# Two-layer modulated trunk with feed-forward blocks, attention, RWKV and convolution

A Trainium2 kernel in Tile, and a series of changes to it. Each change is traced through the code, then its result is given.

Each layer runs a feed-forward block, a mixing block (attention, two RWKV halves, a short convolution) and a second feed-forward block, with the residual in eight tiles `h` of 128 by 512. The large weight products split weights and activations into a high and a low F32R part, and the feed-forward products are rearranged through the sums `P1`, `P2`, `T3` and `T4`. The 128 modulation columns that are not made at the start come from `ada_dot`: `load` fetches a row into an entry of `bufs`, and `dot` takes planned entries strictly in order, only when the caller's pair number matches. Waits between engines and DMAs follow from recorded reads and writes of tiles; `issue_after` adds order on one engine, and sections under `HAND` keep the vector and scalar engines in code order.

## The inputs

The reference program's inputs, by name, type and shape:

~~~text
x: float32 [1, 512, 1024]
c: float32 [1, 1024]
w_ada: float32 [2, 1024, 9216]
b_ada: float32 [2, 9216]
g_ffn1: float32 [2, 1024]
w_ffn1_in: float32 [2, 1024, 5632]
w_ffn1_out: float32 [2, 2816, 1024]
g_mix: float32 [2, 1024]
w_mix_in: float32 [2, 1024, 2560]
w_mix_out: float32 [2, 1024, 1024]
att_q_gain: float32 [2, 64]
att_k_gain: float32 [2, 64]
att_sinks: float32 [2, 8]
rwkv_mu: float32 [2, 1024]
rwkv_w0: float32 [2, 256]
rwkv_w_w2: float32 [2, 64, 256]
rwkv_a0: float32 [2, 256]
rwkv_a_w2: float32 [2, 64, 256]
rwkv_g_w2: float32 [2, 128, 256]
rwkv_k_k: float32 [2, 256]
rwkv_k_a: float32 [2, 256]
rwkv_r_k: float32 [2, 4, 64]
rwkv_gn_w: float32 [2, 256]
rwkv_gn_b: float32 [2, 256]
conv_w: float32 [2, 3, 256]
g_ffn2: float32 [2, 1024]
w_ffn2_in: float32 [2, 1024, 5632]
w_ffn2_out: float32 [2, 2816, 1024]
~~~

## The kernel

This version passes the check below. Parts that the changes do not touch are left out, as marked.

~~~python
import math
from contextlib import ExitStack, contextmanager, nullcontext
import concourse.bass as bass
import concourse.tile as tile
from concourse import mybir
from concourse._compat import with_exitstack
F32 = mybir.dt.float32
F32R = mybir.dt.float32r
I32 = mybir.dt.int32
AF = mybir.ActivationFunctionType
ALU = mybir.AluOpType
AXL = mybir.AxisListType
ORDER = mybir.DependencyInfo(mybir.DependencyClass.Sync, mybir.DependencyReason.DATA)
P = 128
D = 1024
T = 512
L = 2
KD = D // P
FF = 2816
NF = FF // P
EPS = 1e-6
GN_EPS = 64e-5
NB = T // P
CH = 64
NC = T // CH
HB = math.exp(-0.5) / 2
BASE = 16
QE = False
TILES = ("key", "value", "q0", "q1", "q2", "q3", "lo", "k0", "r0", "v0", "c0", "u0", "o0", "k1", "r1", "v1", "gate", "c1", "u1", "o1")
STEPS = ("c0","w1","S00","x0","w1","C00","x1","c1","w1",4,"q0","q1",4,"q2","q3","D01","x2","x3","T0",4,"q4","q5","D02","x4","x5",4,"q6","q7",2,"T1",2,"u","D03","v","x6","x7","D11",2,"r","S10",1,"a0","a1","C10",1,"n0","n1","a2","l0","a3","l1","n2","n3",2,"S12","a4","l2","a5","l3",2,"C12","S13","n4","n5","a6","l4","a7","l5",2,"C13","n6","n7",1,"l6","l7",1)
PAD = 26
GAP = 448
GROUPS = ((0, 12), (12, 22))
DOTS = {
    (0, 0): {0: (0, 1, 2), 1: (3, 4, 5, 6, 7, 0, 1, 2), 2: (0, 1, 2, 3, 0), 4: (0, 1, 2, 3), 5: (4, 5, 6, 7), 6: (4, 5, 6, 7), 7: (4, 5, 6, 7), 8: (5, 6, 7), 9: (6, 7), 10: (7,)},
    (0, 6): {2: (0, 1, 2, 3), 3: (4, 5, 6, 7), 4: (2, 3, 4, 5), 5: (6, 7, 2, 3), 6: (5, 6, 7, 4), 7: (5, 6, 7, 4), 8: (5, 6, 7), 9: (6, 7), 10: (7,)},
    (1, 6): {2: (0, 1), 3: (4, 5), 4: (2, 3), 5: (6, 7)},
}
DOTS[1, 0] = DOTS[0, 6]
MIX_DOTS = ("q1", "q2", "q3", "root", "root", "lo", "lo", "k0", "r0", "v0", "c0")
RWKV_WORK, ATT_WORK, FILL_WORK = 29.8, 15.2, 129.6
def _columns(spec):
    cols, n = {}, 0
    for name, w in spec:
        cols[name] = (n, n + w)
        n += w
    return cols, n
PAR, NPAR = _columns((
# ... lines 49 to 52 left out
CON, NCON = _columns((
# ... lines 54 to 57 left out
def trunk_kernel(ctx, tc, ins, out, layers=L, phases=("ffn1", "mix", "ffn2")):
    nc = tc.nc
    PSUM = bass.MemoryType.PSUM
    const = ctx.enter_context(tc.tile_pool(name="const", bufs=1))
    small_ = ctx.enter_context(tc.tile_pool(name="small", bufs=2))
    hp_ = ctx.enter_context(tc.tile_pool(name="hres", bufs=1))
    wp = ctx.enter_context(tc.tile_pool(name="wp", bufs=3))
    hn0 = ctx.enter_context(tc.tile_pool(name="hn0", bufs=2))
    hnp = ctx.enter_context(tc.tile_pool(name="hnp", bufs=2 * KD - 2))
    hnp.tile([P, GAP // 4], F32, name="gap", tag="gap", bufs=1)
    sp = ctx.enter_context(tc.tile_pool(name="sp", bufs=2))
    ps = ctx.enter_context(tc.tile_pool(name="ps", bufs=4, space=PSUM))
    dram = ctx.enter_context(tc.tile_pool(name="dram", bufs=1, space=bass.MemoryType.DRAM))
    tt, stt, ts = nc.vector.tensor_tensor, nc.vector.scalar_tensor_tensor, nc.vector.tensor_scalar
    act, mm = nc.scalar.activation, nc.tensor.matmul
    def E(name="e", dt=F32):
        return sp.tile([P, T], dt, name=name, tag="e", bufs=4)
    BANKS = ("mm", "r0", "r1", "x")
    turn = [0]
    def psum(shape, name, tag="x"):
        return ps.tile(shape, F32, name=name, tag=tag, bufs=2)
    def psmm(tags=("mm",)):
        turn[0] += 1
        return psum([P, T], "ps_mm", tags[turn[0] % len(tags)])
    def mm3(acc, w, k, x, sl, start, stop):
        wH, wL, xH, xL = w[0][:, k], w[1][:, k], x[0][:, sl], x[1][:, sl]
        mm(acc, wH, xH, start=start, stop=False)
        mm(acc, wH, xL, start=False, stop=False)
        mm(acc, wL, xH, start=False, stop=stop)
    def mm6(acc, w, k, x, start, stop):
        for n, (a, b) in enumerate(((0, 0), (0, 1), (1, 0))):
            for sl in HALVES:
                mm(acc[:, sl], w[a][:, k], x[b][:, sl], start=start and n == 0 and sl is HALVES[0], stop=stop and n == 2, skip_group_check=True)
    def split(hi, lo, src):
        nc.scalar.copy(hi, src)
        return nc.vector.tensor_sub(lo, src, hi.bitcast(F32))
    def rows_of(k, names):
        pool = hnp if k else hn0
        return tuple(pool.tile([P, T], F32R, name=n, tag="hn") for n in names)
    ALL = slice(0, T)
    HALVES = (slice(0, T // 2), slice(T // 2, T))
    rows = (slice(0, CH), slice(CH, P))
    cT = const.tile([P, KD], F32, name="cT")
    nc.sync.dma_start(cT, ins["cT"])
    con = const.tile([P, NCON], F32, name="con")
    nc.sync.dma_start(con[:, :P], ins["con"][:, :P])
    h = [hp_.tile([P, T], F32, name=f"h{i}") for i in range(KD)]
    par = const.tile([P, L, NPAR], F32, name="par")
    nc.sync.dma_start(par, ins["par"])
    const.tile([P, PAD], F32, name="pad")
    cact = const.tile([P, KD], F32, name="cact")
    act(cact, cT, AF.Silu)
    ones_f = sp.tile([P, P], F32, name="ones_f", tag="e", bufs=4)
    nc.vector.memset(ones_f, 1.0)
    ones_r = const.tile([P, P], F32R, name="ones_r")
    nc.scalar.copy(ones_r, ones_f)
    ones = ones_r.bitcast(F32)
    zero = const.tile([P, CH], F32, name="zero")
    nc.vector.memset(zero, 0.0)
    part = const.tile([P, 1], F32, name="part")
    nc.vector.memset(part, 1.0 / 32)
    vals = {}
    for name, v in (("eps", EPS), ("eps64", 64 * EPS), ("gneps", GN_EPS), ("nhb", -HB)):
        t = const.tile([P, 1], F32, name=f"v_{name}")
        nc.vector.memset(t, v)
        vals[name] = t
    def prm(l, name):
        a, b = PAR[name]
        return par[:, l, a:b]
    def cst(name):
        a, b = CON[name]
        return con[:, a:b]
    def rep(name, n):
        a = cst(name)
        return a.unsqueeze(1).to_broadcast([P, n, a.shape[1]])
    def rep2(name, n):
        a = cst(name)
        return a.unsqueeze(1).unsqueeze(1).to_broadcast([P, 2, n, a.shape[1]])
    mod = {}
    todo = [(l, i, k) for l in range(layers) for i in range(9) for k in range(KD)][2 * KD :]
    def ada_dot(out_, w, crep):
        stt(w, w, 1.0, crep, ALU.mult, ALU.mult, accum_out=out_)
    silu_c = []
    def ada_plan(plan, bufs, crow):
# ... lines 142 to 144 left out
        def load(p):
            for n in range(done[0], len(last)):
                q, b, (l, i, k) = last[n]
                if n in rows or q > p + 1 or any(last[m][1] == b for m in range(done[0], n)):
                    continue
                rows[n] = bufs[b]
                nc.gpsimd.dma_start(bufs[b], ins["wadaT"][l, i, k])
        def dot(p, behind=None):
            n = done[0]
            if n == len(last) or last[n][0] != p:
                return
            l, i, k = last[n][2]
            if (l, i) not in mod:
                mod[l, i] = const.tile([P, KD], F32, name=f"mod{l}_{i}")
            k0 = begun.setdefault((l, i), k)
            with tc.issue_after(behind.ins) if behind else nullcontext():
                ada_dot(mod[l, i][:, k : k + 1], rows[n], crow[0])
                if k == KD - 1 or n == len(last) - 1:
                    v = mod[l, i][:, k0 : k + 1]
                    tt(v, v, prm(l, "b_ada")[:, i * KD + k0 : i * KD + k + 1], ALU.add)
            done[0] += 1
            load(p)
        return load, dot
    def new_ss():
        return sp.tile([P, T], F32, name="ss", tag="ss")
# ... lines 170 to 177 left out
    def square(i, sl):
        sq = E("sq")[:, sl]
        act(sq, h[i][:, sl], AF.Square)
        return sq
    def norm(l, g, ish, isc, ss, whole_=False):
        hn = [rows_of(k, ("hnH", "hnL")) for k in range(KD)]
        gm = small_.tile([P, KD], F32, name="gmod", tag="gmod")
        rstd = {}
        def scale(ks=slice(0, KD)):
            stt(gm[:, ks], mod[l, isc][:, ks], 1.0, prm(l, g)[:, ks], ALU.add, ALU.mult)
        def stats(sl, sq=None):
            pt = psum([P, 2], "ps_ss")
            parts = [x for x in (ss[:, sl], sq) if x is not None]
            for b in range(2):
                for x in parts:
                    mm(pt[:, b : b + 1], x[:, b * P : (b + 1) * P], ones[:, :1], start=x is parts[0], stop=x is parts[-1])
            r = E("rstd")[:, :2]
            act(r, pt, AF.Sqrt, bias=vals["eps"], scale=1.0 / D)
            nc.vector.reciprocal(r, r)
            rstd[sl.start] = r
        def spread(sl):
            r, pt = rstd[sl.start], psum([P, T // 2], "ps_rstd", "r0" if sl.start and not whole_ else "x")
            for b in range(2):
                mm(pt[:, b * P : (b + 1) * P], r[:, b : b + 1].to_broadcast([P, P]), cst("ident"), start=True, stop=True)
            rstd[sl.start] = pt
        queue = []
        def apply(sl, ks):
            for i in ks:
                a, sh = hn[i][0][:, sl], mod[l, ish][:, i : i + 1]
                t = E("hn_t")[:, : T // 2]
                stt(t, h[i][:, sl], gm[:, i : i + 1], rstd[sl.start], ALU.mult, ALU.mult)
                queue.append((i, sl, t, sh, act(a, t, AF.Identity, bias=sh)))
                if len(queue) > 1:
                    low()
        def low():
            i, sl, t, sh, a = queue.pop(0)
            return a, stt(hn[i][1][:, sl], t, sh, hn[i][0][:, sl].bitcast(F32), ALU.add, ALU.subtract)
        return hn, scale, stats, spread, apply, low
    loads = []
    lows = [None]
    lead = [HALVES]
    def load_w(src, n=KD, raw=None, pair=None, here=False, parts=False):
        w = raw or wp.tile([P, KD, P], F32, name="wraw", tag="wraw", bufs=2)
        wH, wL = pair or (wp.tile([P, KD, P], F32R, name=x, tag=x, bufs=4) for x in ("wH", "wL"))
        if not here:
            loads.append(nc.sync.dma_start(w[:, :n], src))
        if parts:
            nc.scalar.copy(wH, w)
            return wH, wL, lambda: nc.vector.tensor_sub(wL, w, wH.bitcast(F32))
        lows[0] = split(wH[:, :n], wL[:, :n], w[:, :n])
        return wH, wL
    @contextmanager
    def behind_all(marks):
        with ExitStack() as stack:
            for m in marks:
                stack.enter_context(tc.issue_after(m.ins))
            yield
    def projector(srcs, hn, tags, pts=None, ahead=0, ready=None):
        ws, marks = ready or ([], ())
        def fetch(n):
            with behind_all(marks):
                ws.extend(load_w(s) for s in srcs[len(ws) : n])
        if pts is None:
            pts = [psum([P, T], "ps_mm", tag) for tag in ("mm", "mm", "r1")]
            first_, second_ = lead[0]
            lead[0] = HALVES
            for sl in (first_, second_):
                for k in range(KD):
                    for w, pt in zip(ws, pts):
                        mm3(pt[:, sl], w, k, hn[k], sl, k == 0 and sl is first_, k == KD - 1 and sl is second_)
                    yield
        else:
            ws.extend(None for _ in pts)
            fetch(len(pts) + 2)
        n0 = len(pts)
        fetch(n0 + ahead)
        yield from pts
        for n in range(n0, len(srcs)):
            fetch(n + 1 + ahead)
            w = ws[n]
            pt = psum([P, T], "ps_mm", "r0") if n == n0 == 3 else psmm(tags)
            for k in range(KD):
                mm6(pt, w, k, hn[k], k == 0, k == KD - 1)
                yield
            yield pt
    def residual(pt, i, gate, ss, sl=ALL):
        done = stt(h[i][:, sl], pt, gate[:, i : i + 1], h[i][:, sl], ALU.mult, ALU.add)
        add_ss(ss, i, sl)
        return done
    def last_residual(pt, i, gate, ss, sl):
        residual(pt, i, gate, None, sl)
        return None if ss is None else square(i, sl)
    HAND = {mybir.EngineType.DVE, mybir.EngineType.Activation}
    def close(tiles, gate, ss, steps, raws):
        stats, spread, apply, low, ahead = steps
        lo_, hi_ = HALVES
        def run(pt, seq, sl, first, at=()):
            for n, (w, k, x) in enumerate(seq):
                mm3(pt, w, k, x, sl, first and n == 0, n == len(seq) - 1)
                for m, f in at:
                    if m == n:
                        f()
        def half(i, pt, sl):
            return last_residual(pt, i, gate, ss, sl)
        def into_ss(sq, sl):
            if sq is not None:
                tt(ss[:, sl], ss[:, sl], sq, ALU.add)
        def bank():
            return psmm(BANKS[1:3])[:, : T // 2]
        with tc.manual_schedule(engines=HAND):
            for n, (i, pt, rest, seq) in enumerate(tiles):
                first = pt is None
                pt = bank() if first else pt[:, : T // 2]
                run(pt, rest, lo_, first)
                sq = half(i, pt, lo_)
                if not n:
                    into_ss(sq, lo_)
                    low_part = ahead(2, raws[0], parts=True)
            low_part()
            (i, _, _, seq), (i2, _, _, seq2) = tiles
            pt = bank()
            run(pt, seq, hi_, True, ((4, lambda: stats(lo_, sq)), (7, lambda: spread(lo_))))
            apply(lo_, range(2))
            sq = half(i, pt, hi_)
            apply(lo_, range(2, 4))
            into_ss(sq, hi_)
            pt = bank()
            run(pt, seq2, hi_, True)
            sq = half(i2, pt, hi_)
            apply(lo_, range(4, 6))
            stats(hi_, sq)
            apply(lo_, range(6, KD))
            spread(hi_)
            apply(hi_, range(4))
            ahead(3, raws[1])
            apply(hi_, range(4, KD))
            return low()
    def ffn(l, w_in, w_pair, w_s, hn, im, ss, upcoming, then, ready, first=None, late=None):
        H2 = T // 2
        NP = NF // 2
        NU = (NP + 1) // 2
        lo_, hi_ = HALVES
        with tc.tile_pool(name="act", bufs=1) as ap_:
            com = {n: tuple(ap_.tile([P, 4, H2], F32R, name=x, tag="com", bufs=8) for x in ("comH", "comL")) for n in ("P1", "P2", "T3", "T4")}
            ap_.tile([P, (512 - GAP) // 4], F32, name="gap", tag="gap")
            R = [ap_.tile([P, 2, 2, T], F32, name="raw", tag="raw", bufs=NU) for _ in range(NU)]
            spare = [R[-2][:, 0], R[-2][:, 1], R[-1][:, 0], R[-1][:, 1]]
            flat = lambda x: x.rearrange("p i t -> p (i t)")
            n_first = 4 if first else 2
            tiles = (t for t in projector([w_in[l, j, g] for j in range(2 * n_first) for g in range(2)], hn, BANKS[:3], first, 1, ready) if t is not None)
            waiting, done, after, low = [], [None], [None], [None]
            def queue_behind(*marks):
                return behind_all([m for m in marks if m])
            def hl(w):
                pair = tuple(wp.tile([P, KD, P], F32R, name=x, tag=x, bufs=4) for x in ("wH", "wL"))
                low[0] = split(*pair, w)
                return pair
            order = {}
            def raw(src, tag=None, name=None, after_=None):
                w = (ap_.tile if tag else wp.tile)([P, KD, P], F32, name=tag or "wraw", tag=tag or "wraw", bufs=1 if tag else 2)
                with queue_behind(after[0], order.get(after_)):
                    order[name] = nc.sync.dma_start(w, src)
                return w
            def corner(X):
                return tt(X[:, 0, hi_], X[:, 1, hi_], X[:, 0, hi_], ALU.subtract)
            sums = {}
            def whole(n):
                for m, k in enumerate((2 * n, 2 * n + 4)):
                    for i in range(2):
                        tt(spare[2 * n + m][:, i], *(t.bitcast(F32) for t in hn[k + i]), ALU.add)
            def combine(name):
                tags = {"P1": "third", "P2": "sum1", "T3": "third"} if first else {"P1": "crep", "P2": "sum1", "T3": "crep"}
                q = sums["P2"] if name == "T4" else ap_.tile([P, 4, H2], F32, name="q", tag=tags[name], bufs=1)
                sums[name] = q
                for n in range(2):
                    x1, x2, y = spare[2 * n], spare[2 * n + 1], q[:, 2 * n : 2 * n + 2]
                    if name == "P1":
                        tt(y, x1[:, :, lo_], x1[:, :, hi_], ALU.subtract)
                    elif name == "P2":
                        stt(y, x2[:, :, hi_], -1.0, sums["P1"][:, 2 * n : 2 * n + 2], ALU.mult, ALU.subtract)
                    elif name == "T3":
                        tt(y, x2[:, :, hi_], x1[:, :, hi_], ALU.subtract)
                    else:
                        stt(y, y, -1.0, x2[:, :, lo_], ALU.mult, ALU.subtract)
                split(*com[name], q)
            P1, P2, T3, T4 = ([tuple(t[:, k] for t in com[n]) for k in range(4)] for n in ("P1", "P2", "T3", "T4"))
            B11, B21, B22 = ([tuple(t[:, sl] for t in hn[k0 + k]) for k in range(4)] for k0, sl in ((0, lo_), (4, lo_), (4, hi_)))
            def prod(pt, w, x, start, parts=(0, 1)):
                for i in parts:
                    for k in range(4):
# ... lines 368 to 376 left out
            def begin_rows():
                crow.append(ap_.tile([P, D], F32, name="crow", tag="crep", bufs=1))
                nc.sync.dma_start(crow[0], silu_c[0])
            def dots(behind, p):
                dot_(p, behind)
            def pair_in(p):
                load_rows(p)
                A = lambda g, kh: w_pair[l, p, g, kh]
                turns = ("r0", "r1") if p % 2 else ("r1", "r0")
                pD, pF, pG = (psum([P, 2, H2], n, t) for n, t in zip(("ps_d", "ps_f", "ps_g"), ("mm",) + turns))
                X = R[p // 2][:, p % 2]
                half_ = lambda n: E(n).rearrange("p (i t) -> p i t", i=2)
                alone, second_ = p == n_first == 2, p == n_first + 1 == 3
                S = raw(A(1, 0), ("sum0", "sum1")[p % 2], after_="a00")
                nc.gpsimd.dma_start(S, A(1, 1), accum_op=ALU.add)
                with queue_behind(order["s2"] if second_ else None):
                    S_ = hl(S)
# ... lines 394 to 444 left out
                dots(mark, p)
                def rest(between=None):
                    prod(pD, hl(raw(A(1, 1))), T4, False)
                    if between:
                        between()
                    return tt(X[:, :, lo_], gate, pD, ALU.mult)
                waiting.append(rest)
            S_, chain, ready_ = {}, {}, {}
            def queued(eng, *args, **kw):
                with queue_behind(chain.get(eng)):
                    chain[eng] = eng.dma_start(*args, **kw)
            def sum_of(u):
                n, src = 4 * size[u], [w_s[l, 1, kh, :, tall[u]].rearrange("p k m c -> p (k m) c") for kh in range(2)]
                if u < 5:
                    S_[u] = ap_.tile([P, KD, P], F32, name="sum", tag=("sum1", "third", "crep", "first", "sum0")[u], bufs=1)
                else:
                    S_[u] = hnp.tile([P, 4, P], F32, name="rowk", tag="hn")
# ... lines 462 to 464 left out
            def out_product(rest):
                cg = small_.tile([P, KD], F32, name="cg", tag="cg")
# ... lines 467 to 470 left out
                def block(ks, mh, kh):
                    return w_s[l, mh, kh, :, ks].rearrange("p k m c -> p (k m) c")
                def row_tile(k):
                    return (hn0 if k < 2 else hnp).tile([P, 4, P], F32, name="rowk", tag="hn")
                def load(name, u):
# ... lines 476 to 485 left out
                    elif name == "Y" and u < 4:
                        w = wp.tile([P, KD, P], F32, name="wraw", tag="wraw", bufs=2)
# ... lines 488 to 495 left out
                    elif name == "W":
                        early[u] = wp.tile([P, KD, P], F32, name="wraw", tag="wraw", bufs=2) if u != 2 else flat(spare[3]).rearrange("p (k c) -> p k c", c=P)
# ... lines 498 to 505 left out
                    if name == "A1":
                        pool, tag, bufs = (ap_, "com", 8) if u in (2, 3) else (wp, "wraw", 2)
                        w = pool.tile([P, KD, P], F32, name="wraw", tag=tag, bufs=bufs)
                        queued(nc.sync, w[:, :n], block(tall[u], 0, 1))
                    elif name == "A3":
                        if u < 5:
                            w = ap_.tile([P, KD, P], F32, name="sum", tag=("sum1", "third", "crep", "first", "sum0")[u], bufs=1)
                        else:
                            w = hnp.tile([P, 4, P], F32, name="rowk", tag="hn")
# ... lines 515 to 524 left out
                def weights(name, u):
                    if name == "A3" and u > 1:
                        w = ap_.tile([P, 2, KD, P], F32R, name="wHL", tag="raw", bufs=NU)
                        pair = (w[:, 0], w[:, 1])
                    elif name == "A3":
                        pair = tuple(ap_.tile([P, KD, P], F32R, name=x, tag="com", bufs=8) for x in ("wH", "wL"))
                    else:
                        pair = tuple(wp.tile([P, KD, P], F32R, name=x, tag=x, bufs=4) for x in ("wH", "wL"))
# ... lines 533 to 539 left out
                    return pair
                def parts(u):
                    return (R[u][:, : size[u], i, sl] for i in range(2) for sl in (lo_, hi_))
                def halves(name, u):
                    a, d, b, c = parts(u)
                    x = ap_.tile([P, 2, 2, H2], F32R, name="xs", tag="com", bufs=8)
# ... lines 546 to 571 left out
                made = set()
                def prepare(t, ahead=2):
                    for d in dues.pop(t, ()):
                        load(*d)
                    v = t + ahead
                    if 0 <= v < len(units) and v not in made:
                        made.add(v)
                        q, u = units[v]
                        ready_[q, u] = weights(plan[q][0], u), halves(plan[q][1], u)
                def run(q, us, ms):
                    pt, start = plan[q][2:4]
                    for m in ms:
                        for u in us:
                            (wH, wL), x = ready_[q, u]
                            for k in range(size[u]):
                                for n, (w, y) in enumerate(((wH, 0), (wH, 1), (wL, 0))):
                                    mm(pt[m // 2][:, m % 2], w[:, 4 * k + m], x[:, y, k], start=start and u + k + n + m % 2 == 0, stop=u == NU - 1 and n == 2, skip_group_check=True)
# ... lines 589 to 599 left out
                def begin_loads():
                    for t in range(-6, 0):
                        prepare(t)
# ... lines 603 to 649 left out
                def update(q, ms):
                    pt = plan[q][2]
                    half, sl, _ = plan[q][4][0]
                    for m in ms:
                        i = 4 * half + m
                        stt(h[i][:, sl], pt[m // 2][:, m % 2], cg[:, i : i + 1], h[i][:, sl], ALU.mult, ALU.add)
                def squares(sl, ms):
                    return [square(4 + m, sl) for m in ms]
                def total(sqs, sl):
                    for sq in sqs:
                        tt(ss[:, sl], ss[:, sl], sq, ALU.add)
                def nothing(t):
                    for _ in unit(t):
                        pass
                with tc.manual_schedule(engines=HAND):
# ... lines 665 to 678 left out
                    nothing(end + 1)
                    stats(hi_)
                    load("W", 3)
                    prepare(end + 2)
                    nothing(end + 2)
                    spread(hi_)
                    prepare(end + 3)
                    nothing(end + 3)
                    nothing(end + 4)
                    apply(hi_, range(4))
                    for n, m in enumerate(unit(len(units) - 1)):
                        update(6, (m,))
                        sqs = squares(lo_, (m,))
                        if n < 3:
                            apply(hi_, range(4 + n, 5 + n))
                            total(sqs, lo_)
                    stats(lo_, sqs[0])
                    if silu:
                        act(E("none")[:, :1], vals["eps"], AF.Silu)
                    apply(hi_, range(7, KD))
                    spread(lo_)
                    apply(lo_, range(KD))
                    ahead(3, early[3], True)
                    lead[0] = (hi_, lo_)
                    low_()
                    return ()
            when = dict(zip((9, 11, 12, 13, 14, 15) if first else range(6), (0, 1, "P1", "P2", "T3", "T4")))
            beside = lambda m: m in when and (combine if type(when[m]) is str else whole)(when[m])
            for p in range(NP):
                if p < n_first:
                    X = R[p // 2][:, p % 2]
                    for i in range(2):
                        j = 2 * p + i
                        pg = next(tiles)
                        beside(2 * j)
                        pu = next(tiles)
                        if j == 1 and not first:
                            load_rows(1)
                        if first and not crow:
                            begin_rows()
                            load_rows(-1)
                        if first and j == 6:
                            load_rows(3)
                        s = E("silu")
                        if first and j < 2:
                            rstd, bias = late
                            up = E("up")
                            tt(s, pg, rstd, ALU.mult)
                            act(s, s, AF.Silu, bias=bias[:, 2 * j : 2 * j + 1])
                            stt(up, pu, -1.0, rstd, ALU.mult, ALU.mult)
                            mark = stt(X[:, i], up, bias[:, 2 * j + 1 : 2 * j + 2], s, ALU.subtract, ALU.mult)
                        else:
                            act(s, pg, AF.Silu)
                            mark = stt(X[:, i], s, -1.0, pu, ALU.mult, ALU.mult)
                        if i:
                            mark = corner(X)
                        beside(2 * j + 1)
                        if first:
                            for _ in range(5 - i if p == 1 else 3 * (p + i > 0)):
                                dots(mark, p)
                else:
                    if not crow:
                        begin_rows()
                    after[0] = loads[-2] if p <= n_first + 1 else None
# ... lines 743 to 745 left out
    def mix(l, hn, ss, mp, then, ready):
        wi, wo1, wo2 = ins["wmi"], ins["wmo1"], ins["wmo2"]
        def small(name, w, bufs=2):
            return mp.tile([P, w], F32, name=name, tag=name, bufs=bufs)
        def pair(name):
            return rows_of(name != "y4", (name + "H", name + "L"))
        def S(q, name, shape=(P, T)):
            return mp.tile(list(shape), F32, name=f"{name}{q}", tag=f"s{q}", bufs=8)
        def U(q, name, shape):
            return mp.tile(shape, F32, name=f"{name}{q}", tag=f"u{q}", bufs=4)
        def EQ(q, name):
            return mp.tile([P, T], F32, name=name, tag=f"e{q}", bufs=2)
        def EA(name):
            return mp.tile([P, T], F32, name=name, tag="ea", bufs=3)
        def A(name):
            return mp.tile([P, T], F32, name=name, tag="att", bufs=2)
        def headsum(src, name, tag="x"):
            pt = psum([P, T], name, tag)
            mm(pt, cst("bones"), src, start=True, stop=True)
            return pt
        def behind(m, other):
            if other is not None:
                tc.add_manual_dep(m.ins, other.ins.name, ORDER, reason="neighbours on the array run together")
        chunks = lambda t: t.rearrange("p (c t) -> p c t", t=CH)
        blocks = lambda t: t.rearrange("p (b c) -> p b c", c=P)
        lw = mp.tile([P, 2 * P], F32, name="lw", tag="lw")
        nc.sync.dma_start(lw, ins["lora"][l])
        mu, cwp = prm(l, "mu"), prm(l, "cw")
        cm = small_.tile([P, KD], F32, name="cm", tag="cg")
# ... lines 775 to 778 left out
        def shifted(pt, j, z):
            act(z, pt, AF.Copy, scale=got["om"][:, j : j + 1])
            got["moved"] = stt(z[:, 1:], pt[:, : T - 1], mu[:, j : j + 1], z[:, 1:], ALU.mult, ALU.add)
            return z
        def products():
# ... lines 784 to 802 left out
            qr = mp.tile([P, 4, T], F32, name="qr", tag="qr")
# ... lines 804 to 810 left out
            load_rows(1)
            def dots(name):
                for n, at in enumerate(MIX_DOTS):
                    if at == name:
                        dot(n, got["moved"])
            for name in TILES:
# ... lines 817 to 825 left out
                    def scale_key(sq, kt):
                        pk = headsum(sq, "ps_ks")
                        rk = EA("rk")
                        act(rk, pk, AF.Sqrt, bias=vals["eps"], scale=1.0 / CH)
                        nc.vector.reciprocal(rk, rk)
                        stt(kt, kt, gqk, rk, ALU.mult, ALU.mult)
                    later.append([2, lambda sq=sq, kt=kt: scale_key(sq, kt)])
                elif name == "value":
# ... lines 834 to 837 left out
                    for b in range(NB):
                        nc.tensor.transpose(pv[:, b], vr[:, b * P : (b + 1) * P], cst("ident"))
                    got["V"] = blocks(A("V"))
                    nc.scalar.copy(got["V"], pv)
                elif kind == "q":
                    nc.scalar.copy(qr[:, q], pt)
                    got["moved"] = lows[0]
                    sqs.append(E("qsq") if QE else S(q % 2, "qsq"))
                    act(sqs[-1], pt, AF.Square)
                    if len(sqs) == 4:
                        dots("q3")
                        yield
                        pq = psum([P, T], "ps_q")
                        with tc.manual_schedule(engines={mybir.EngineType.PE}):
                            for i in range(4):
                                mm(pq[32 * i : 32 * i + 32], cst("bones")[:, CH - 16 : CH + 16], sqs[i], start=True, stop=True)
                        qs = EA("qsum")
                        nc.scalar.copy(qs, pq)
                        yield
                        pq = psum([P, NB, P], "ps_qt")
                        for b in range(NB):
                            nc.tensor.transpose(pq[:, b], qs[:, b * P : (b + 1) * P], cst("ident"))
                        act(rq.rearrange("p (b i g) -> p b i g", i=4, g=2), pq.rearrange("p b (i g r) -> p b i g r", i=4, g=2)[:, :, :, :, 0], AF.Sqrt, bias=vals["eps64"])
                        got["moved"] = nc.vector.reciprocal(rq, rq)
                        dots("root")
                elif name == "lo":
                    got["lo"] = shifted(pt, 6, S(1, "lo"))
                    act(got["lo"][:64], got["lo"][:64], AF.Tanh)
                elif kind in into:
                    into[kind][q] = shifted(pt, {"r": 0, "k": 2, "v": 4}[kind] + q, S(q, kind))
                elif name == "gate":
                    gd = shifted(pt, 7, mp.tile([P, T], F32, name="gd", tag="gd"))
                    act(gd, gd, AF.Tanh, scale=0.5)
                    ts(gd, gd, 0.5, 0.5, ALU.mult, ALU.add)
                    got["gd"] = gd
                elif kind == "c":
                    cc = EA("conv_c")
                    nc.scalar.copy(cc, pt)
                    conv[q] = cc
                elif kind == "u":
                    u = EA("conv_u")
                    tt(u, pt, conv[q], ALU.mult)
                    cv = mp.tile([P, T], F32, name="conv_y", tag="cv", bufs=1) if q == 0 else EA("conv_y")
# ... lines 881 to 885 left out
                    cv = conv[q]
                    tt(cv, pt, cv, ALU.mult)
                    yc.append(cv)
                if name != "q3":
                    dots(name)
                if seen >= {"key", "value", "q0", "q1", "q2", "q3"}:
                    done.add("att")
                for q in range(2):
                    if seen >= {"lo", f"k{q}", f"r{q}", f"v{q}"}:
                        done.add(f"rwkv{q}")
            xs = [pair(f"y{k}") for k in range(6)]
            for k in (4, 5):
                split(*xs[k], yc[k - 4])
            done.add("in")
            while "ya" not in done:
                yield "stuck"
            for k in range(4):
                split(*xs[k], qr[:, k])
            got["xs"] = xs
            for i in range(KD - 2):
                w = load_w(wo1[l, i, :, :6], 6)
# ... lines 907 to 912 left out
            for i in (6, 7):
                hl = tuple(mp.tile([P, KD, P], F32R, name=x, tag="u0", bufs=4) for x in ("wH", "wL"))
# ... lines 915 to 921 left out
        def rwkv(q):
            R = f"r{q}"
# ... lines 924 to 965 left out
            AR = U(q, "AR", [P, 2, NC, CH])
# ... lines 967 to 975 left out
            def pairs(src, name, other):
                M = U(q, name, [P, 2, NB, 2, CH])
# ... lines 978 to 991 left out
            LT = B_[:, :, :, 0]
            dl = dram.tile([P, 2 * NB, CH], F32, name="dl", tag=f"dl{q}", bufs=2)
            nc.sync.dma_start(dl, LT.rearrange("p e b t -> p (e b) t"))
            NM = CH // BASE
            NT = 2 * NM * 2 * NB
            square = lambda t: t[:NT, : BASE * BASE].rearrange("p (t u) -> p t u", u=BASE)
            G = square(EQ(q, "G"))
            for c in range(2):
# ... lines 1000 to 1004 left out
            V_ = square(EQ(q, "inv"))
            nc.gpsimd.memset(V_, 0.0)
            nc.gpsimd.memset(V_.rearrange("p t u -> p (t u)")[:, :: BASE + 1], 1.0)
            for s in range(BASE - 1):
                n = BASE - 1 - s
                t = mp.tile([NT, BASE * BASE // 4], F32, name="elim", tag=f"el{q}")[:, : n * (s + 1)].rearrange("p (t u) -> p t u", u=s + 1)
                nc.gpsimd.tensor_tensor(t, G[:, s, s + 1 :].unsqueeze(2).to_broadcast([NT, n, s + 1]), V_[:, s : s + 1, : s + 1].to_broadcast([NT, n, s + 1]), ALU.mult)
                nc.gpsimd.tensor_tensor(V_[:, s + 1 :, : s + 1], V_[:, s + 1 :, : s + 1], t, ALU.subtract)
            di = dram.tile([2 * NM, 2 * NB, BASE, BASE], F32, name="di", tag=f"di{q}", bufs=2)
            nc.sync.dma_start(di.rearrange("m n t u -> (m n) t u"), V_)
            C_ = EQ(q, "C")[:, : 2 * NB * BASE].rearrange("p (n u) -> p n u", u=BASE)
            for m in range(2 * NM):
                nc.sync.dma_start(C_[m * BASE : (m + 1) * BASE], di[m].rearrange("n t u -> t n u"))
            AX = U(q, "AX", [P, 2, NB, 2, CH])
            def tmajor(src, name):
                pt = psum([P, NB, P], name, R)
                for b in range(NB):
                    nc.tensor.transpose(pt[:, b], src[:, b * P : (b + 1) * P], cst("ident"))
                return pt
            def tcopy(src, name):
                t = blocks(S(q, name))
                nc.scalar.copy(t, tmajor(src, "ps_" + name))
                return t
            def alphas():
                pt = tmajor(AR[:, 0].rearrange("p c t -> p (c t)"), "ps_ta")
                for e in range(2):
                    nc.scalar.copy(AX[:, e, :, 0], pt[:, :, rows[e]])
# ... lines 1032 to 1052 left out
            T_ = S(q, "T", (P, 2, NB, CH))
            TT = S(q, "TT", (P, 2, NB, CH))
# ... lines 1055 to 1058 left out
            X = S(q, "X", (P, 2, NB, CH))
            def each(name, lhs, rhs):
                pt = psum([P, 2, NB, CH], name, R)
                for e in range(2):
                    for b in range(NB):
                        for c in range(2):
                            mm(pt[rows[c], e, b], lhs[rows[c], e, b], rhs[rows[c], e, b], start=True, stop=True)
                return pt
# ... lines 1067 to 1085 left out
            GT = chunks(S(q, "GT"))
            N = chunks(S(q, "N"))
# ... lines 1088 to 1104 left out
            RT = S(q, "RT")
# ... lines 1106 to 1141 left out
            if q == 0:
                got["gw"] = mp.tile([P, 2 * P], F32, name="gw", tag="lw")
# ... lines 1144 to 1151 left out
        def attention():
            kt, V, qr, rq = got["kt"], got["V"], got["qr"], got["rq"]
            snk = prm(l, "sinks").rearrange("p (i g) -> p g i", g=2)
            def scores(b):
                qs = slice(b * P, (b + 1) * P)
                both = [mp.tile([P, 4, P], F32, name="Sc", tag="Sc", bufs=2) for _ in range(2)]
# ... lines 1158 to 1220 left out
        prod = products()
        live, waiting = {}, {"rwkv0": lambda: rwkv(0), "rwkv1": lambda: rwkv(1), "att": attention}
        left, fill, credit = 2 * RWKV_WORK + ATT_WORK, FILL_WORK, 0.0
        more = True
# ... lines 1225 to 1255 left out
        raws = mp.tile([P, 2, KD, P], F32, name="wraw", tag="qr")
# ... lines 1257 to 1270 left out
    def normed(n, ss):
        l, p = seq[n]
        g, im = what[p]
        return norm(l, g, im, im + 1, ss, n > 0 and seq[n - 1][1] != "mix")
    def first_weights(n):
        l, p = seq[n]
        if p == "mix":
            return [ins["wmi"][l, k] for k in range(4)]
        return [ins["w1i" if p == "ffn1" else "w2i"][l, *divmod(k, 2)] for k in range(4)]
    def begin(pool):
# ... lines 1281 to 1283 left out
        col = {n: pool.tile([P, KD], F32, name=n, tag=n) for n in ("sum", "gb", "gm0", "sh0")}
        w4, wH, wL = (pool.tile([P, 4, KD, P], dt, name=n, tag=n) for n, dt in (("w4", F32), ("w4H", F32R), ("w4L", F32R)))
        src = ins["w1i"][0, :2].rearrange("j g p k c -> p (j g) k c")
        wa, row = {}, {}
        def fetch(i, m):
            wa[i, m] = pool.tile([P, 2, D], F32, name="wada", tag="wada", bufs=6)
            nc.sync.dma_start(wa[i, m], ins["wa0"][i, m])
        def fetch_w(m):
            ks = slice(2 * m, 2 * m + 2)
            nc.sync.dma_start(w4[:, :, ks], src[:, :, ks])
        def sums(i, m):
# ... lines 1295 to 1299 left out
            x = wp.tile([P, 2 * P], F32, name="asum", tag="wL", bufs=4)
            nc.scalar.copy(x, pt)
            row[i, m] = x
        def columns(i, m):
            pt = psum([P, 2], "ps_col", "r0")
            for n in range(2):
                mm(pt[:, n : n + 1], row[i, m][:, n * P : (n + 1) * P], part, start=True, stop=True)
            made(i, m, pt)
        def dots(i, m):
            for n in range(2):
                ada_dot(col["sum"][:, 2 * m + n : 2 * m + n + 1], wa[i, m][:, n], crep)
            made(i, m, col["sum"][:, 2 * m : 2 * m + 2])
# ... lines 1312 to 1336 left out
        def warm(n):
            for _ in range(n):
                mm(pw.rearrange("p (a b) -> p a b", b=P), ones_r, wide, start=True, stop=True)
        warm(3)
        crep = pool.tile([P, D], F32, name="crep", tag="crep")
        def c_row(hf):
            pt = psum([P, 4, P], "ps_crep")
            for k in range(4):
                mm(pt[:, k], cT[:, 4 * hf + k : 4 * hf + k + 1].to_broadcast([P, P]), cst("ident"), start=True, stop=True)
            act(crep[:, hf * 512 : hf * 512 + 512], pt.rearrange("p k n -> p (k n)"), AF.Silu)
        silu_c.append(dram.tile([P, D], F32, name="silu_c", tag="silu_c", bufs=1))
# ... lines 1348 to 1356 left out
        with tc.manual_schedule(engines=HAND | {mybir.EngineType.PE}):
            pss = psum([P, T], "ps_ss")
            sqs = {}
            def square_(k):
                sqs[k] = E("sq")
                act(sqs[k], h[k], AF.Square)
            def total(m):
                for c in range(4):
                    mm(pss[32 * c : 32 * c + 32], ones[:, :32], sqs[4 * m + c], start=m == 0, stop=m == 1, skip_group_check=True)
            def turned():
                x, pt = E("sst"), psum([P, NB], "ps_sst")
                nc.scalar.copy(x, pss)
                for b in range(NB):
                    mm(pt[:, b : b + 1], x[:, b * P : (b + 1) * P], part, start=True, stop=True)
                act(r, pt, AF.Sqrt, bias=vals["eps"], scale=1.0 / D)
            r = pool.tile([P, NB], F32, name="rstd_t", tag="rstd_t")
            pts = [psum([P, T], "ps_mm", tag) for tag in ("mm", "mm", "r1", "r0")]
            def spread():
                pt = psum([P, T], "ps_rstd", "r0")
                for b in range(NB):
                    mm(pt[:, b * P : (b + 1) * P], r[:, b : b + 1].to_broadcast([P, P]), cst("ident"), start=True, stop=True)
                nc.scalar.copy(rstd, pt)
            rstd = new_ss()
            groups = [(n, k) for m in range(4) for k in (2 * m, 2 * m + 1) for n in range(4)]
            def product():
                n, k = groups.pop(0)
                mm6(pts[n], (wH[:, n], wL[:, n]), k, xs[k], k == 0, k == KD - 1)
# ... lines 1384 to 1419 left out
        bias = small_.tile([P, 4], F32, name="bias", tag="bias", bufs=1)
        nc.vector.tensor_copy(bias, pt)
        return hn, pts, (rstd, bias)
    with tc.tile_pool(name="first", bufs=1) as fp:
        hn, first, late = begin(fp)
    ready = None
    for n, (l, p) in enumerate(seq):
# ... lines 1427 to 1429 left out
        def then():
# ... lines 1431 to 1435 left out
            srcs = first_weights(n + 1)
            def ahead(k, raw, here=False, parts=False):
                wH, wL, *low = load_w(srcs[k], KD, raw, None, here, parts)
                ws.append((wH, wL))
                return low[0] if low else None
            return steps + [ahead]
        if p == "mix":
            with tc.tile_pool(name="mix", bufs=1) as mp:
# ... lines 1444 to 1484 left out
    def cols(v, n):
        return v.reshape(L, n, P).transpose(2, 0, 1)
    def twice(v):
        return np.concatenate([v, v], axis=1).T[:, :, None]
# ... lines 1489 to 1498 left out
    def lower(k, u, v):
        return (u >> (k + 1) == v >> (k + 1)) & ((u >> k) & 1 == 1) & ((v >> k) & 1 == 0)
# ... lines 1501 to 1505 left out
def kernel(**inputs):
# ... lines 1507 to 1511 left out
    ins = {k[3:]: nc.dram_tensor(k, v.shape, mybir.dt.from_np(v.dtype), kind="ExternalInput").ap() for k, v in arrays.items()}
    out = nc.dram_tensor("out", (KD, P, T), F32, kind="ExternalOutput").ap()
# ... lines 1514 to 1518 left out
~~~

## The check

Each version is built for the chip and then run in the instruction-level simulator with its race detector on. The run must end, and the outputs must be finite and agree with the reference within bounds. A version can fail by a data race (a PSUM bank conflict among them), a semaphore race, a deadlock, NaN or inf, wrong values, a read of memory that it has not written, or a refusal by the build. The simulator fills memory that was never written with NaN and refuses most reads of bytes that still belong to an earlier tile. Tile gives a tile its slot at its first write; tiles of one tag take their slots in the order in which the code first writes them, while other ready work may be reordered; a deadlock over slots is found when the kernel is built.

## Change 1, to the kernel above

~~~diff
--- before.py
+++ after.py
@@ -32,12 +32,12 @@
 GAP = 448
 GROUPS = ((0, 12), (12, 22))
 DOTS = {
-    (0, 0): {0: (0, 1, 2), 1: (3, 4, 5, 6, 7, 0, 1, 2), 2: (0, 1, 2, 3, 0), 4: (0, 1, 2, 3), 5: (4, 5, 6, 7), 6: (4, 5, 6, 7), 7: (4, 5, 6, 7), 8: (5, 6, 7), 9: (6, 7), 10: (7,)},
+    (0, 0): {1: (0, 1, 2, 3, 4, 5, 6, 7), 2: (0, 1, 2, 3, 0), 4: (0, 1, 2, 3), 5: (4, 5, 6, 7), 6: (4, 5, 6, 7), 7: (4, 5, 6, 7), 8: (5, 6, 7), 9: (6, 7), 10: (7,)},
     (0, 6): {2: (0, 1, 2, 3), 3: (4, 5, 6, 7), 4: (2, 3, 4, 5), 5: (6, 7, 2, 3), 6: (5, 6, 7, 4), 7: (5, 6, 7, 4), 8: (5, 6, 7), 9: (6, 7), 10: (7,)},
-    (1, 6): {2: (0, 1), 3: (4, 5), 4: (2, 3), 5: (6, 7)},
+    (1, 6): {2: (0, 1), 3: (4, 5), 4: (2, 3), 5: (6,)},
 }
 DOTS[1, 0] = DOTS[0, 6]
-MIX_DOTS = ("q1", "q2", "q3", "root", "root", "lo", "lo", "k0", "r0", "v0", "c0")
+MIX_DOTS = ("q1", "q2", "q3", "q3", "q3", "sum", "sum", "root", "root", "lo", "lo", "k0", "r0")
 RWKV_WORK, ATT_WORK, FILL_WORK = 29.8, 15.2, 129.6
 def _columns(spec):
     cols, n = {}, 0
@@ -346,7 +346,7 @@
                     for i in range(2):
                         tt(spare[2 * n + m][:, i], *(t.bitcast(F32) for t in hn[k + i]), ALU.add)
             def combine(name):
-                tags = {"P1": "third", "P2": "sum1", "T3": "third"} if first else {"P1": "crep", "P2": "sum1", "T3": "crep"}
+                tags = {"P1": "first", "P2": "sum1", "T3": "first"} if first else {"P1": "crep", "P2": "sum1", "T3": "crep"}
                 q = sums["P2"] if name == "T4" else ap_.tile([P, 4, H2], F32, name="q", tag=tags[name], bufs=1)
                 sums[name] = q
                 for n in range(2):
@@ -691,8 +691,8 @@
                         sqs = squares(lo_, (m,))
                         if n < 3:
                             apply(hi_, range(4 + n, 5 + n))
-                            total(sqs, lo_)
-                    stats(lo_, sqs[0])
+                        total(sqs, lo_)
+                    stats(lo_)
                     if silu:
                         act(E("none")[:, :1], vals["eps"], AF.Silu)
                     apply(hi_, range(7, KD))
@@ -716,7 +716,7 @@
                             load_rows(1)
                         if first and not crow:
                             begin_rows()
-                            load_rows(-1)
+                            load_rows(0)
                         if first and j == 6:
                             load_rows(3)
                         s = E("silu")
@@ -734,7 +734,7 @@
                             mark = corner(X)
                         beside(2 * j + 1)
                         if first:
-                            for _ in range(5 - i if p == 1 else 3 * (p + i > 0)):
+                            for _ in range(5 - i if p == 1 else 3):
                                 dots(mark, p)
                 else:
                     if not crow:
@@ -853,6 +853,8 @@
                                 mm(pq[32 * i : 32 * i + 32], cst("bones")[:, CH - 16 : CH + 16], sqs[i], start=True, stop=True)
                         qs = EA("qsum")
                         nc.scalar.copy(qs, pq)
+                        got["moved"] = lows[0]
+                        dots("sum")
                         yield
                         pq = psum([P, NB, P], "ps_qt")
                         for b in range(NB):
@@ -1008,8 +1010,8 @@
             for s in range(BASE - 1):
                 n = BASE - 1 - s
                 t = mp.tile([NT, BASE * BASE // 4], F32, name="elim", tag=f"el{q}")[:, : n * (s + 1)].rearrange("p (t u) -> p t u", u=s + 1)
-                nc.gpsimd.tensor_tensor(t, G[:, s, s + 1 :].unsqueeze(2).to_broadcast([NT, n, s + 1]), V_[:, s : s + 1, : s + 1].to_broadcast([NT, n, s + 1]), ALU.mult)
-                nc.gpsimd.tensor_tensor(V_[:, s + 1 :, : s + 1], V_[:, s + 1 :, : s + 1], t, ALU.subtract)
+                tt(t, G[:, s, s + 1 :].unsqueeze(2).to_broadcast([NT, n, s + 1]), V_[:, s : s + 1, : s + 1].to_broadcast([NT, n, s + 1]), ALU.mult)
+                tt(V_[:, s + 1 :, : s + 1], V_[:, s + 1 :, : s + 1], t, ALU.subtract)
             di = dram.tile([2 * NM, 2 * NB, BASE, BASE], F32, name="di", tag=f"di{q}", bufs=2)
             nc.sync.dma_start(di.rearrange("m n t u -> (m n) t u"), V_)
             C_ = EQ(q, "C")[:, : 2 * NB * BASE].rearrange("p (n u) -> p n u", u=BASE)
~~~

The change re-plans `DOTS` and `MIX_DOTS` with matching calls, puts the first ffn's `P1` and `T3` sums in tag `first`, adds the last square into `ss`, and runs the elimination on the vector engine. Two things are to be checked: whether every planned dot has its row loaded and runs before its `mod` column is read, and whether the `first` slot is free when `combine` writes `q`.

`todo` holds 2 * 9 * 8 - 16 = 128 dots. The plan, with one dot per name in `MIX_DOTS`, now gives 35 + 13 + 30 + 30 + 13 + 7 = 128, with running totals 35, 48, 78, 108 and 121. `load_rows(0)` fetches pair 1's eight rows, each `dot` ends with `load(p)`, which admits entries up to pair p + 1, and `load_rows(3)` admits pair 4. Pair 1 makes 5 + 4 calls for eight entries, pair 2 makes six for five, and pairs 4 to 10 keep their entries. Dot 48, which ends `mod[0, 7]`, runs at `r0`, formerly `v0`; dot 120, which ends `mod[1, 7]`, at `k0`, formerly `c0`. Pair 5 of the last ffn makes dot 128, so `mod[1, 8]` is whole. Every `mod` tile that another ffn plan completes is whole by its pair 8 of pairs 0 to 10.

`P1` and `T3` run at `j` 6 and 7. No other line of the branch `p < n_first` writes tag `first`, so `P1` finds its one slot empty. `T3` waits for `P1`'s `split` and for `P2`'s read of `sums["P1"]`, both earlier lines. `q` and the tag's later tiles are 4096 bytes per partition each. In `ffn` `total` now adds all four squares, so `stats(lo_)` counts each once; the vector elimination gets its waits from the recorded accesses to `G`, `V_` and `t`.

Verdict: it passes the check.

Result: the version passed the check.

## Change 2, on top of change 1

~~~diff
--- before.py
+++ after.py
@@ -289,14 +289,11 @@
                 first = pt is None
                 pt = bank() if first else pt[:, : T // 2]
                 run(pt, rest, lo_, first)
-                sq = half(i, pt, lo_)
-                if not n:
-                    into_ss(sq, lo_)
-                    low_part = ahead(2, raws[0], parts=True)
-            low_part()
+                into_ss(half(i, pt, lo_), lo_)
             (i, _, _, seq), (i2, _, _, seq2) = tiles
             pt = bank()
-            run(pt, seq, hi_, True, ((4, lambda: stats(lo_, sq)), (7, lambda: spread(lo_))))
+            run(pt, seq, hi_, True, ((4, lambda: stats(lo_)), (7, lambda: spread(lo_))))
+            ahead(2, raws[0])
             apply(lo_, range(2))
             sq = half(i, pt, hi_)
             apply(lo_, range(2, 4))
@@ -305,7 +302,8 @@
             run(pt, seq2, hi_, True)
             sq = half(i2, pt, hi_)
             apply(lo_, range(4, 6))
-            stats(hi_, sq)
+            into_ss(sq, hi_)
+            stats(hi_)
             apply(lo_, range(6, KD))
             spread(hi_)
             apply(hi_, range(4))
@@ -346,7 +344,7 @@
                     for i in range(2):
                         tt(spare[2 * n + m][:, i], *(t.bitcast(F32) for t in hn[k + i]), ALU.add)
             def combine(name):
-                tags = {"P1": "first", "P2": "sum1", "T3": "first"} if first else {"P1": "crep", "P2": "sum1", "T3": "crep"}
+                tags = {"P1": "third", "P2": "sum1", "T3": "third"} if first else {"P1": "crep", "P2": "sum1", "T3": "crep"}
                 q = sums["P2"] if name == "T4" else ap_.tile([P, 4, H2], F32, name="q", tag=tags[name], bufs=1)
                 sums[name] = q
                 for n in range(2):
@@ -691,8 +689,8 @@
                         sqs = squares(lo_, (m,))
                         if n < 3:
                             apply(hi_, range(4 + n, 5 + n))
-                        total(sqs, lo_)
-                    stats(lo_)
+                            total(sqs, lo_)
+                    stats(lo_, sqs[0])
                     if silu:
                         act(E("none")[:, :1], vals["eps"], AF.Silu)
                     apply(hi_, range(7, KD))
~~~

The change adds every square into `ss` before `stats` in `close`, moves `ahead(2, raws[0])` after the first upper-half run, and restores tag `third` and `stats(lo_, sqs[0])` in `ffn`. Two things are to be checked: whether each square enters each half's statistics exactly once, and whether `ahead` gets its `wH` and `wL` slots at its new place in the `HAND` order.

`half` returns one square per block and half. In the loop `into_ss(half(i, pt, lo_), lo_)` runs for both tiles, and `stats(lo_)` stands inside the next `run`, after both adds; without `sq`, its `parts` holds only `ss[:, sl]`. For the upper half `into_ss(sq, hi_)` stands once for `i`, and once for `i2` directly before `stats(hi_)`. The matmuls of `stats` read the columns that these adds write, so they wait for them. In `ffn`, `total` adds squares 0 to 2, and `sqs[0]` brings the fourth as a second accumulating matmul. Each square counts once.

`ahead(2, raws[0])` takes one tile each of `wH` and `wL`, tags with `bufs=4`, and `split` writes both. The lines it moved across write `e` tiles, banks, `h` and `ss`, and take no tile of these tags. It is still the next tile of each tag, before `ahead(3, raws[1])`, and every read that lay before its old place lies before the new one. Its copy waits for a DMA and a slot that depend on earlier lines only, so the `HAND` order closes no circle.

Verdict: it passes the check.

Result: the version passed the check.

## Change 3, on top of change 1

~~~diff
--- before.py
+++ after.py
@@ -346,7 +346,7 @@
                     for i in range(2):
                         tt(spare[2 * n + m][:, i], *(t.bitcast(F32) for t in hn[k + i]), ALU.add)
             def combine(name):
-                tags = {"P1": "first", "P2": "sum1", "T3": "first"} if first else {"P1": "crep", "P2": "sum1", "T3": "crep"}
+                tags = {"P1": "third", "P2": "sum1", "T3": "third"} if first else {"P1": "crep", "P2": "sum1", "T3": "crep"}
                 q = sums["P2"] if name == "T4" else ap_.tile([P, 4, H2], F32, name="q", tag=tags[name], bufs=1)
                 sums[name] = q
                 for n in range(2):
@@ -691,8 +691,8 @@
                         sqs = squares(lo_, (m,))
                         if n < 3:
                             apply(hi_, range(4 + n, 5 + n))
-                        total(sqs, lo_)
-                    stats(lo_)
+                            total(sqs, lo_)
+                    stats(lo_, sqs[0])
                     if silu:
                         act(E("none")[:, :1], vals["eps"], AF.Silu)
                     apply(hi_, range(7, KD))
@@ -1010,8 +1010,8 @@
             for s in range(BASE - 1):
                 n = BASE - 1 - s
                 t = mp.tile([NT, BASE * BASE // 4], F32, name="elim", tag=f"el{q}")[:, : n * (s + 1)].rearrange("p (t u) -> p t u", u=s + 1)
-                tt(t, G[:, s, s + 1 :].unsqueeze(2).to_broadcast([NT, n, s + 1]), V_[:, s : s + 1, : s + 1].to_broadcast([NT, n, s + 1]), ALU.mult)
-                tt(V_[:, s + 1 :, : s + 1], V_[:, s + 1 :, : s + 1], t, ALU.subtract)
+                nc.gpsimd.tensor_tensor(t, G[:, s, s + 1 :].unsqueeze(2).to_broadcast([NT, n, s + 1]), V_[:, s : s + 1, : s + 1].to_broadcast([NT, n, s + 1]), ALU.mult)
+                nc.gpsimd.tensor_tensor(V_[:, s + 1 :, : s + 1], V_[:, s + 1 :, : s + 1], t, ALU.subtract)
             di = dram.tile([2 * NM, 2 * NB, BASE, BASE], F32, name="di", tag=f"di{q}", bufs=2)
             nc.sync.dma_start(di.rearrange("m n t u -> (m n) t u"), V_)
             C_ = EQ(q, "C")[:, : 2 * NB * BASE].rearrange("p (n u) -> p n u", u=BASE)
~~~

The change puts the first ffn's `P1` and `T3` sums in tag `third`, passes the last square to `stats(lo_, sqs[0])` instead of adding it to `ss`, and runs the elimination on `gpsimd`. Two things are to be checked: whether the `third` slot is free at each first write of `q`, and whether each `gpsimd` step reads `t` and `V_` after the writes it depends on.

In the first ffn `when` maps 12 to 15 to `P1`, `P2`, `T3` and `T4`, so all four run at `j` 6 and 7. `P1` and `T3` ask for tag `third` with `bufs=1`; `P2` takes `sum1`, which `T4` reuses. The branch `p < n_first` writes no other tile of tag `third`, so `P1` takes an empty slot of pool `act`. Its readers, its own `split` and the `stt` of `P2` on `sums["P1"]`, are written before `T3`, so `T3` waits only on earlier lines.

At step `s` the multiply reads row `s` of `V_` and writes `t`; the subtract reads `t` and changes rows `s + 1` and up. Each is a recorded access and waits for its producer, and tag `el{q}` has one slot, so the next multiply also waits for this subtract. `t` needs at most 8 * 8 = 64 columns and has 64. The Trainium skill, "GPSIMD Engine Reference", warns of a Pool instruction that reads partitions another core wrote; here all operands lie on the same 64 partitions, so each core meets only its own rows.

Verdict: it passes the check.

Result: the version passed the check.

## Change 4, to the kernel above

~~~diff
--- before.py
+++ after.py
@@ -716,9 +716,7 @@
                             load_rows(1)
                         if first and not crow:
                             begin_rows()
-                            load_rows(-1)
-                        if first and j == 6:
-                            load_rows(3)
+                            load_rows(0)
                         s = E("silu")
                         if first and j < 2:
                             rstd, bias = late
@@ -734,7 +732,7 @@
                             mark = corner(X)
                         beside(2 * j + 1)
                         if first:
-                            for _ in range(5 - i if p == 1 else 3 * (p + i > 0)):
+                            for _ in range(5 - i if p == 1 else 3):
                                 dots(mark, p)
                 else:
                     if not crow:
~~~

The change calls `load_rows(0)` at the first tile, removes `load_rows(3)` at `j == 6`, and lets `dots` run three times after the very first tile. Two things are to be checked: whether the rows planned for pair 4 are loaded before `dots` reads them, and whether each early load finds its entry of `bufs` no longer needed by a previous use.

The plan has three entries for pair 0, eight for pair 1, five for pair 2 and then `(0, 1, 2, 3)` for pair 4. After pair 2, `load(2)` stops at `q > p + 1`, and in pair 3 `dot` returns at `last[n][0] != p` before loading. The next load is the first line of `pair_in`, `load_rows(p)`, which admits pairs 4 and 5. `done[0]` is then 3 + 8 + 5 = 16, and entries 16 to 19 name four different places, so all are fetched ahead of `dots(mark, p)`; each `stt` waits for its row's DMA.

At `j == 0`, `load_rows(0)` fills 0 to 2 for pair 0 and 3 to 7 for pair 1; the three repeats of 0 to 2 are held by `any(last[m][1] == b for m in range(done[0], n))`. The starting kernel fills 3 to 7 at `j == 1`, after `corner(X)`, and `parts` still needs that `X`, so these entries share no bytes with it. There, the lines between write only `E` tiles, `X`, and dot 0's row and column. The three new dots free 0, 1 and 2, and each refill waits for the `stt` that used the entry.

Verdict: it passes the check.

Result: the version passed the check.

## Change 5, to the kernel above

~~~diff
--- before.py
+++ after.py
@@ -734,7 +734,7 @@
                             mark = corner(X)
                         beside(2 * j + 1)
                         if first:
-                            for _ in range(5 - i if p == 1 else 3 * (p + i > 0)):
+                            for _ in range(5 - i if p == 1 else 3):
                                 dots(mark, p)
                 else:
                     if not crow:
~~~

The change lets `dots` be called three times after the first tile of pair 0 in the first ffn, where it was not called before. Two things are to be checked: whether `crow[0]` and the pair's rows have landed before `ada_dot` reads them at `j == 0`, and whether the loads that follow each dot overwrite an entry of `bufs` only after that dot has read it.

At `j == 0`, `begin_rows()` starts the DMA into `crow[0]`, and `load_rows(-1)` starts three into `bufs` 0 to 2. The new calls stand below `beside(2 * j + 1)`, later than both. `ada_dot` is one vector `stt` that reads the row and `crow[0]`, so it waits for both DMAs; the Trainium skill, "DMA: Bandwidth & Descriptors", puts completion at the full count of 16. `issue_after` only sets it behind `mark`, the earlier `stt` into `X[:, i]`. The three calls use pair 0's three entries, and the calls at `i` 1 return because the next entry belongs to pair 1.

After dot 0, `load(0)` admits pair 1's entries for 3 to 7 and the repeat of 0; repeats of 1 and 2 wait for dots 1 and 2 by the `any(...)` test. Each refill is written after the `stt` that reads and rewrites its entry, so it waits for it. The loads of 3 to 7 formerly came after `corner(X)`, and `parts` needs that `X` later, so they do not lie on it. Between the two points only `E` tiles, `X`, and the columns and entries 0 to 2 of pair 0's dots are written.

Verdict: it passes the check.

Result: the version passed the check.

## Change 6, on top of change 2

~~~diff
--- before.py
+++ after.py
@@ -1008,8 +1008,8 @@
             for s in range(BASE - 1):
                 n = BASE - 1 - s
                 t = mp.tile([NT, BASE * BASE // 4], F32, name="elim", tag=f"el{q}")[:, : n * (s + 1)].rearrange("p (t u) -> p t u", u=s + 1)
-                tt(t, G[:, s, s + 1 :].unsqueeze(2).to_broadcast([NT, n, s + 1]), V_[:, s : s + 1, : s + 1].to_broadcast([NT, n, s + 1]), ALU.mult)
-                tt(V_[:, s + 1 :, : s + 1], V_[:, s + 1 :, : s + 1], t, ALU.subtract)
+                nc.gpsimd.tensor_tensor(t, G[:, s, s + 1 :].unsqueeze(2).to_broadcast([NT, n, s + 1]), V_[:, s : s + 1, : s + 1].to_broadcast([NT, n, s + 1]), ALU.mult)
+                nc.gpsimd.tensor_tensor(V_[:, s + 1 :, : s + 1], V_[:, s + 1 :, : s + 1], t, ALU.subtract)
             di = dram.tile([2 * NM, 2 * NB, BASE, BASE], F32, name="di", tag=f"di{q}", bufs=2)
             nc.sync.dma_start(di.rearrange("m n t u -> (m n) t u"), V_)
             C_ = EQ(q, "C")[:, : 2 * NB * BASE].rearrange("p (n u) -> p n u", u=BASE)
~~~

The change moves the multiply and subtract of the elimination loop in `rwkv` from the vector engine to `gpsimd`. Two things are to be checked: whether each `gpsimd` step reads `G`, `t` and `V_` after the writes it depends on, and whether the DMA from `V_` into `di` and the reuse of tag `e{q}` by `C_` wait for the last `gpsimd` access.

`NT` is 2 * 4 * 2 * 4 = 64, so `G`, `t` and `V_` all occupy partitions 0 to 63, and 15 steps issue 30 `gpsimd` instructions. The multiply at `s` reads `G[:, s, s + 1 :]`, filled before the loop, and row `s` of `V_`, last changed by the subtract at `s - 1`, or by the memsets when `s` is 0. The subtract reads the `t` just written. Every pair is recorded on its tile and gets a wait; with one slot in `el{q}`, a new `t` also waits for the last subtract. Each core handles its own 16 partitions throughout, so no core reads rows that another wrote.

The DMA into `di` reads the whole of `V_`, so it waits for the subtract at `s` = 14, whose completion means all cores' writes have landed in SBUF. That subtract needed the last multiply, the last reader of `G`. The eight DMAs into `C_` read `di` and wait for the DMA that wrote it, the last reader of `V_`. Tag `e{q}` has two slots, and this chain ends the use of both `G` and `V_` before `C_` is written.

Verdict: it passes the check.

Result: the version passed the check.
